# Stick-breaking scores moved to split float32r matmuls with stacked q and k operands, and the buffers, staging and semaphores around them rearranged

A Trainium2 kernel in raw Bass, reviewed for correctness before it was run.

## The reference

~~~python
import math
import jax, jax.numpy as jnp
from jax import lax
import numpy as np
D_MODEL = 1024
BATCH = 1
SEQ = 1024
DEPTH = 1
CHUNK = 64
Q_BLOCK = 128
HEAD_DIM = 64
SB_HEADS = 8
SW_HEADS = 8
SW_KV_HEADS = 2
SW_GROUP = SW_HEADS // SW_KV_HEADS
SB_WIDTH = SB_HEADS * HEAD_DIM
SW_WIDTH = SW_HEADS * HEAD_DIM
SW_KV_WIDTH = SW_KV_HEADS * HEAD_DIM
MIX_WIDTH = SB_WIDTH + SW_WIDTH
IN_WIDTH = 3 * SB_WIDTH + SW_WIDTH + 2 * SW_KV_WIDTH
IN_SPLITS = [SB_WIDTH, 2 * SB_WIDTH, 3 * SB_WIDTH, 3 * SB_WIDTH + SW_WIDTH,
             3 * SB_WIDTH + SW_WIDTH + SW_KV_WIDTH]
WINDOW = 128
WINDOW_CHUNKS = WINDOW // CHUNK
KV_SPAN = 2 * Q_BLOCK
N_BUCKETS = 32
MAX_DISTANCE = 128
N_EXPERTS = 32
TOP_K = 4
D_FF = 1024
SWIGLU_LIMIT = 7.0
SWIGLU_ALPHA = 1.702
MOE_BLOCK = 128
RMS_EPS = 1e-5
kernel_name = "hybrid_stickbreak_swa_sinks_moe_block"
def rms_norm(x, g):
    xf = x.astype(jnp.float32)
    y = xf * lax.rsqrt(jnp.mean(xf * xf, axis=-1, keepdims=True) + RMS_EPS)
    return (y * g.astype(jnp.float32)).astype(x.dtype)
def t5_bucket(rel):
    nb = N_BUCKETS // 2
    max_exact = nb // 2
    bucket = jnp.where(rel > 0, nb, 0)
    n = jnp.abs(rel)
    nf = jnp.maximum(n, 1).astype(jnp.float32)
    large = max_exact + (jnp.log(nf / max_exact) / math.log(MAX_DISTANCE / max_exact)
                         * (nb - max_exact)).astype(jnp.int32)
    large = jnp.minimum(large, nb - 1)
    return bucket + jnp.where(n < max_exact, n, large)
def stick_breaking_attention(q, k, v):
    S = q.shape[1]
    scale = HEAD_DIM ** -0.5
    outs = []
    for blk in range(S // Q_BLOCK):
        start = blk * Q_BLOCK
        end = start + Q_BLOCK
        kb, vb = k[:, :end], v[:, :end]
        z = jnp.einsum('bqhd,bkhd->bhqk', q[:, start:end], kb,
                       preferred_element_type=jnp.float32) * scale
        q_pos = start + jnp.arange(Q_BLOCK)
        k_pos = jnp.arange(end)
        strict = k_pos[None, :] < q_pos[:, None]
        log_1m = jnp.where(strict, jax.nn.log_sigmoid(-z), 0.0)
        between = lax.cumsum(log_1m, axis=3, reverse=True) - log_1m
        w = jnp.where(strict, jnp.exp(jax.nn.log_sigmoid(z) + between), 0.0)
        outs.append(jnp.einsum('bhqk,bkhd->bqhd', w.astype(v.dtype), vb))
    return jnp.concatenate(outs, axis=1)
def sliding_window_attention(q, k, v, rel_bias, sinks):
    B, S = q.shape[:2]
    nb = S // Q_BLOCK
    scale = HEAD_DIM ** -0.5
    qb = q.reshape(B, nb, Q_BLOCK, SW_KV_HEADS, SW_GROUP, HEAD_DIM)
    def band(t):
        tp = jnp.pad(t, ((0, 0), (Q_BLOCK, 0), (0, 0), (0, 0)))
        tp = tp.reshape(B, nb + 1, Q_BLOCK, SW_KV_HEADS, HEAD_DIM)
        return jnp.concatenate([tp[:, :-1], tp[:, 1:]], axis=2)
    kb, vb = band(k), band(v)
    s = jnp.einsum('bnqhgd,bnkhd->bnhgqk', qb, kb,
                   preferred_element_type=jnp.float32) * scale
    s = s + rel_bias.reshape(SW_KV_HEADS, SW_GROUP, Q_BLOCK, KV_SPAN)
    qi = jnp.arange(Q_BLOCK)
    kj = jnp.arange(KV_SPAN) - Q_BLOCK
    dchunk = qi[:, None] // CHUNK - kj[None, :] // CHUNK
    band_mask = (dchunk >= 0) & (dchunk <= WINDOW_CHUNKS)
    k_valid = (jnp.arange(nb)[:, None] * Q_BLOCK + kj[None, :]) >= 0
    mask = band_mask[None] & k_valid[:, None, :]
    s = jnp.where(mask[None, :, None, None], s, -jnp.inf)
    sink = jnp.broadcast_to(sinks.astype(jnp.float32).reshape(1, 1, SW_KV_HEADS, SW_GROUP, 1, 1),
                            s.shape[:-1] + (1,))
    p = jax.nn.softmax(jnp.concatenate([s, sink], axis=-1), axis=-1)[..., :-1]
    o = jnp.einsum('bnhgqk,bnkhd->bnqhgd', p.astype(v.dtype), vb)
    return o.reshape(B, S, SW_WIDTH)
def moe_ffn(h, w_router, b_router, w_gate_up, b_gate_up, w_down, b_down):
    B, S, D = h.shape
    T = B * S
    xt = h.reshape(T, D)
    logits = jnp.matmul(xt, w_router, preferred_element_type=jnp.float32) + b_router.astype(jnp.float32)
    top_val, top_idx = lax.top_k(logits, TOP_K)
    gates = jax.nn.softmax(top_val, axis=-1)
    A = T * TOP_K
    flat_e = top_idx.reshape(A)
    order = jnp.argsort(flat_e)
    sorted_e = flat_e[order]
    counts = jnp.bincount(flat_e, length=N_EXPERTS)
    padded = (counts + MOE_BLOCK - 1) // MOE_BLOCK * MOE_BLOCK
    start = jnp.cumsum(counts) - counts
    pend = jnp.cumsum(padded)
    pstart = pend - padded
    dest = pstart[sorted_e] + jnp.arange(A) - start[sorted_e]
    P = A + N_EXPERTS * MOE_BLOCK
    n_blocks = P // MOE_BLOCK
    xs = jnp.zeros((P, D), h.dtype).at[dest].set(xt[order // TOP_K])
    block_e = jnp.searchsorted(pend, jnp.arange(n_blocks) * MOE_BLOCK, side='right')
    block_e = jnp.minimum(block_e, N_EXPERTS - 1).astype(jnp.int32)
    def expert_block(args):
        xb, e = args
        gu = xb @ w_gate_up[e] + b_gate_up[e]
        gate = jnp.minimum(gu[:, :D_FF], SWIGLU_LIMIT)
        up = jnp.clip(gu[:, D_FF:], -SWIGLU_LIMIT, SWIGLU_LIMIT)
        act = (up + 1.0) * (gate * jax.nn.sigmoid(SWIGLU_ALPHA * gate))
        return act @ w_down[e] + b_down[e]
    ys = lax.map(expert_block, (xs.reshape(n_blocks, MOE_BLOCK, D), block_e)).reshape(P, D)
    y_assign = jnp.zeros((A, D), h.dtype).at[order].set(ys[dest])
    out = jnp.einsum('tkd,tk->td', y_assign.reshape(T, TOP_K, D), gates.astype(h.dtype))
    return out.reshape(B, S, D)
def setup_inputs(seed: int = 0) -> dict:
    key = jax.random.key(seed)
    ks = jax.random.split(key, 20)
    f32 = jnp.float32
    n = lambda k, shape, s: (jax.random.normal(k, shape, f32) * s)
    return {
        "x": n(ks[0], (BATCH, SEQ, D_MODEL), 1.0),
        "attn_norm": 1.0 + n(ks[1], (DEPTH, D_MODEL), 0.05),
        "w_in": n(ks[2], (DEPTH, D_MODEL, IN_WIDTH), D_MODEL ** -0.5),
        "b_in": n(ks[3], (DEPTH, IN_WIDTH), 0.02),
        "sb_out_norm": 1.0 + n(ks[4], (DEPTH, SB_WIDTH), 0.05),
        "sw_out_norm": 1.0 + n(ks[5], (DEPTH, SW_WIDTH), 0.05),
        "sinks": n(ks[6], (DEPTH, SW_HEADS), 0.5),
        "rel_bias_table": n(ks[7], (N_BUCKETS, SW_HEADS), 0.5),
        "w_out": n(ks[8], (DEPTH, MIX_WIDTH, D_MODEL), MIX_WIDTH ** -0.5),
        "b_out": n(ks[9], (DEPTH, D_MODEL), 0.02),
        "ffn_norm": 1.0 + n(ks[10], (DEPTH, D_MODEL), 0.05),
        "w_router": n(ks[11], (DEPTH, D_MODEL, N_EXPERTS), D_MODEL ** -0.5),
        "b_router": n(ks[12], (DEPTH, N_EXPERTS), 0.01),
        "w_gate_up": n(ks[13], (DEPTH, N_EXPERTS, D_MODEL, 2 * D_FF), D_MODEL ** -0.5),
        "b_gate_up": n(ks[14], (DEPTH, N_EXPERTS, 2 * D_FF), 0.02),
        "w_down": n(ks[15], (DEPTH, N_EXPERTS, D_FF, D_MODEL), D_FF ** -0.5),
        "b_down": n(ks[16], (DEPTH, N_EXPERTS, D_MODEL), 0.02),
        "final_norm": 1.0 + n(ks[17], (D_MODEL,), 0.05),
    }
def reference(x, attn_norm, w_in, b_in, sb_out_norm, sw_out_norm, sinks, rel_bias_table,
              w_out, b_out, ffn_norm, w_router, b_router, w_gate_up, b_gate_up, w_down, b_down,
              final_norm):
    B, S, _ = x.shape
    qi = jnp.arange(Q_BLOCK)
    kj = jnp.arange(KV_SPAN) - Q_BLOCK
    buckets = t5_bucket(kj[None, :] - qi[:, None])
    rel_bias = jnp.transpose(rel_bias_table.astype(jnp.float32)[buckets], (2, 0, 1))
    for l in range(DEPTH):
        h = rms_norm(x, attn_norm[l])
        proj = h @ w_in[l] + b_in[l]
        sb_q, sb_k, sb_v, sw_q, sw_k, sw_v = jnp.split(proj, IN_SPLITS, axis=-1)
        sb = stick_breaking_attention(sb_q.reshape(B, S, SB_HEADS, HEAD_DIM),
                                      sb_k.reshape(B, S, SB_HEADS, HEAD_DIM),
                                      sb_v.reshape(B, S, SB_HEADS, HEAD_DIM)).reshape(B, S, SB_WIDTH)
        sw = sliding_window_attention(sw_q.reshape(B, S, SW_HEADS, HEAD_DIM),
                                      sw_k.reshape(B, S, SW_KV_HEADS, HEAD_DIM),
                                      sw_v.reshape(B, S, SW_KV_HEADS, HEAD_DIM),
                                      rel_bias, sinks[l])
        mixed = jnp.concatenate([rms_norm(sb, sb_out_norm[l]), rms_norm(sw, sw_out_norm[l])], axis=-1)
        x = x + mixed @ w_out[l] + b_out[l]
        x = x + moe_ffn(rms_norm(x, ffn_norm[l]), w_router[l], b_router[l],
                        w_gate_up[l], b_gate_up[l], w_down[l], b_down[l])
    return rms_norm(x, final_norm)
_drawn_inputs = setup_inputs
def setup_inputs(seed=0):
    import zlib
    import numpy as np
    out = dict(_drawn_inputs(seed))
    spreads = {}
    factors = {'sinks': 6.489, 'b_gate_up': 6.841, 'b_down': 7.836}
    for name, (base, spread) in spreads.items():
        noise = np.random.default_rng([zlib.crc32(name.encode()), seed]).standard_normal(out[name].shape)
        drawn = base * np.exp(spread * noise) if base else spread * noise
        out[name] = __import__('jax').numpy.asarray(drawn.astype(out[name].dtype))
    for name, factor in factors.items():
        out[name] = (out[name] * factor).astype(out[name].dtype)
    return out
~~~

## The kernel before

This version passed the check below.

Parts that the change does not touch are left out, as marked.

~~~python
from contextlib import ExitStack
import numpy as np
import concourse.bass as bass
from concourse import mybir
ALU = mybir.AluOpType
ACT = mybir.ActivationFunctionType
AX = mybir.AxisListType
F32 = mybir.dt.float32
F32R = mybir.dt.float32r
BF16 = mybir.dt.bfloat16
I32 = mybir.dt.int32
U32 = mybir.dt.uint32
P = 128
D = 1024
S = 1024
KT = D // P
NT = S // P
HD = 64
NH = 8
FF = 1024
FT = FF // P
NE = 32
TOPK = 4
EXTRA = 64
ITEM = P + EXTRA
N_OVER = S * TOPK // (ITEM + 1) + 1
MAX_ITEMS = NE + N_OVER
NEG = -1.0e30
EPS = 1e-5
N_BUCKETS, MAX_DISTANCE = 32, 128
SPAN = 2 * P
REL = 384
LIMIT, ALPHA = 7.0, 1.702
LN_EXP_TABLES = 6
QK_CHUNKS, V_CHUNKS = 13, 5
CHUNKS = QK_CHUNKS + V_CHUNKS
W_SLOTS = 4
PAIRS = NH // 2
ORDER = (0, 4, 13, 1, 5, 14, 12, 2, 6, 15, 17, 3, 7, 16, 8, 9, 10, 11)
PAIR_CHUNKS = (3, 6, 10, 14)
FIRST, AHEAD = 3, (4, 4, 4, 3)
V_ORDER = (13, 14, 15, 17, 16)
HALF = 512
UNITS, RING = 3 * KT, 5
PARTS = (4, 2)
BAND = NH // 2
MIX_TURN = 2 * BAND
LAST = BAND * (NT - 1) + 20
SLOTS = (S // ITEM) * ITEM + ITEM
WORDS = 16
SLOT_LOADS = 16 * (2 + sum(PARTS))
IDX_WORDS = 1 + sum(PARTS)
C_ID, C_CAUSAL, C_TRI = 0, P, 2 * P
C_ROWS = 3 * P
C_FIRST = C_ROWS + NT * IDX_WORDS
C_HALF = C_FIRST + NE
C_RELU = C_HALF + 1
C_SILU = C_RELU + 1
C_ITEM_NO = C_SILU + 1
C_CODE = C_ITEM_NO + N_OVER
C_PICK = C_CODE + NE
CONST_COLS = C_PICK + NE
def program(nc, x, attn_norm, w_in, b_in, sb_out_norm, sw_out_norm, sinks, rel_bias_table, w_out, b_out,
# ... lines 64 to 69 left out
    h2_dram = nc.dram_tensor("h2_rows", [S + 2 * P, D], F32).ap()
    slot_dram = nc.dram_tensor("slot_rows", [NE * SLOTS, WORDS], I32).ap()
    acc_dram = nc.dram_tensor("residual_rows", [S + 2 * P, D], F32).ap()
    rel_dram = nc.dram_tensor("rel_rows", [P, NH, REL], F32).ap()
    with ExitStack() as ctx:
        base = 16512
        KB = 1024
        def at(name, shape, dtype, offset):
            return nc.alloc_sbuf_tensor_at(name, shape, dtype, offset=base + offset)
        def sem(name):
            return ctx.enter_context(nc.semaphore(name))
        cst = at("cst", [P, CONST_COLS], F32, 0)
        o = (CONST_COLS * 4 + 31) // 32 * 32
        def keep(name, shape, dtype):
            nonlocal o
            n = int(np.prod(shape[1:])) * (2 if dtype == BF16 else 4)
            t = at(name, shape, dtype, o)
            o += (n + 31) // 32 * 32
            return t
        tri_b = keep("tri_b", [P, P], BF16)
        ident_b = keep("ident_b", [P, P], BF16)
        causal_b = keep("causal_b", [P, P], BF16)
        ones_b = keep("ones_b", [P, P], BF16)
        in_bias = keep("in_bias", [P, CHUNKS], F32)
        record = keep("record", [P, NT, TOPK, WORDS], I32)
        slot_row = keep("slot_row", [P, NT, TOPK], I32)
        choice = keep("choice", [P, TOPK, NE], F32)
        codes = keep("codes", [P, NE], F32)
        code4 = keep("code4", [P, 8], F32)
        gate4 = keep("gate4", [P, TOPK], F32)
        mask_b = keep("mask_b", [P, NT, NE], BF16)
        item_tab = keep("item_tab", [P, 3 * MAX_ITEMS + 1], I32)
        cnt = keep("cnt", [P, NE], F32)
        st = keep("st", [P, 96], F32)
# ... lines 104 to 109 left out
        scat_idx = keep("scat_idx", [P, 8], I32)
        pick = keep("pick", [P, P], F32R)
        assert o <= 18 * KB, o
        R, M, W, X, Y, Z, V = (18 * KB, 114 * KB, 146 * KB, 186 * KB, 186 * KB, 194 * KB, 202 * KB)
        def kb(name, shape, dtype, k):
            return at(name, shape, dtype, k * KB)
        hT_high = kb("hT_high", [P, KT, S], F32R, 18)
        hT_low = kb("hT_low", [P, KT, S], F32R, 50)
        w_st = kb("w_st", [P, W_SLOTS, KT, P], F32, 82)
        in_high = kb("in_high", [P, 2, KT, P], F32R, 98)
        in_low = kb("in_low", [P, 2, KT, P], F32R, 106)
        qk_pair = kb("qk_pair", [P, 2, 2, S], F32, 114)
        qk_sw = kb("qk_sw", [P, 5, S], F32, 130)
        v_pair = kb("v_pair", [P, 2, NT, P], F32, 150)
        v_sw = kb("v_sw", [P, NT, P], F32, 158)
        v_t = kb("v_t", [P, 2, 512], F32, 162)
        tA = kb("tA", [P, 2, S], F32, 166)
        tB = kb("tB", [P, 2, S], F32, 174)
        wT = kb("wT", [P, 2, NT, P], F32, 182)
        o_sb = kb("o_sb", [P, NT, 512], F32, 190)
        mix_bc = kb("mix_bc", [P, 2, 512], F32, 110)
        xn = kb("xn", [P, 2, D], F32, 166)
        onehot = kb("onehot", [NE, REL], F32, 174)
        rel_tab = kb("rel_tab", [NE, NH], F32, 176)
        rel_row = kb("rel_row", [NH, REL], F32, 177)
        inb_rows = kb("inb_rows", [CHUNKS, P], F32, 179)
        xt = kb("xt", [P, 3, D], F32, 190)
        attn_bc = kb("attn_bc", [P, D], F32, 202)
        swbias = kb("swbias", [P, NH, SPAN], F32, 114)
        x2 = kb("x2", [P, 2, D], F32, 122)
        tD = kb("tD", [P, 2, 4, P], F32, 150)
# ... lines 141 to 179 left out
        GT = at("GT", [NE, S], F32, Y + 4 * KB)
# ... lines 181 to 193 left out
        bank = ctx.enter_context(nc.psum_tensor("bank", [P, 8, 512], F32))
        ident = cst[:, C_ID:C_ID + P]
        def col(k):
            return st[:, k:k + 1]
        d_const = sem("d_const")
        d_rel = sem("d_rel")
        d_rows = sem("d_rows")
        d_attn = sem("d_attn")
        d_x = [sem(f"d_x{k}") for k in range(3)]
        d_w = [sem(f"d_w{k}") for k in range(W_SLOTS)]
        d_vb = sem("d_vb")
        d_relw = sem("d_relw")
        d_swb = sem("d_swb")
        d_mix = sem("d_mix")
        d_wo = sem("d_wo")
        d_x2 = [sem(f"d_x2{k}") for k in range(2)]
        d_bout = sem("d_bout")
        d_tail = sem("d_tail")
        d_h2 = sem("d_h2")
        d_acc = [sem(f"d_acc{k}") for k in range(2)]
        d_gu = [sem(f"d_gu{k}") for k in range(KT)]
        d_dn = [sem(f"d_dn{k}") for k in range(FT // 2)]
        d_bias = sem("d_bias")
        d_gather, d_gather_over = sem("d_gather"), sem("d_gather_over")
# ... lines 218 to 223 left out
        dve_step = sem("dve_step")
        act_step = sem("act_step")
        setup_pe = sem("setup_pe")
        setup_done = sem("setup_done")
        ssq_done, var_done, rstd_done = sem("ssq_done"), sem("var_done"), sem("rstd_done")
        xn_done, xnT_ready, hT_done = sem("xn_done"), sem("xnT_ready"), sem("hT_done")
        hT_high_done = sem("hT_high_done")
        in_high_ready, in_split = sem("in_high_ready"), sem("in_split")
        v_done, o_kept = sem("v_done"), sem("o_kept")
        proj_ready, proj_done = sem("proj_ready"), sem("proj_done")
        bias_ready = sem("bias_ready")
        z_ready, ln_done, sum_done = sem("z_ready"), sem("ln_done"), sem("sum_done")
        logw_ready, w_ready = sem("logw_ready"), sem("w_ready")
        wt_psum, wt_done, o_done = sem("wt_psum"), sem("wt_done"), sem("o_done")
        o_row_done, mix_ssq, mix_var, mix_rstd, mix_ready = (
            sem("o_row_done"), sem("mix_ssq"), sem("mix_var"), sem("mix_rstd"), sem("mix_ready"))
        es_in, es_done = sem("es_in"), sem("es_done")
        wo_high_ready, wo_split = sem("wo_high_ready"), sem("wo_split")
        mix_high_ready, mix_split = sem("mix_high_ready"), sem("mix_split")
# ... lines 243 to 267 left out
        SB = len(units)
        units += [(i, j, "sw") for i in range(NT) for j in range(BAND)]
        NU = len(units)
        STEPS = NU - SB
# ... lines 272 to 300 left out
        HALF_STEPS = 3 * KT
        fill_end, halves_at, at_step = [], {}, 2 * FIRST * HALF_STEPS
        for p in range(PAIRS):
            begin = at_step
            for j in range(16):
# ... lines 306 to 309 left out
                want = begin + 2 * HALF_STEPS * first + 2 * HALF_STEPS * steps * so_far // whole
                stop = min(want, (at_step // HALF_STEPS + 1) * HALF_STEPS) if j not in (11, 15) else want
                halves_at[16 * p + j] = range(at_step // HALF_STEPS, stop // HALF_STEPS)
                at_step = stop
                fill_end.append(stop)
        assert at_step == 2 * CHUNKS * HALF_STEPS
        def v_half(n):
            c = ORDER[n // 2]
            return 2 * V_ORDER.index(c) + n % 2 if c >= QK_CHUNKS else None
        def v_halves_at(u):
            return [v_half(n) for n in halves_at.get(u, ()) if v_half(n) is not None]
        groups, first_group = [], {}
        def add_groups(key, n):
            first_group[key] = len(groups)
            for b in range(0, n, 4):
                groups.append((key, b, min(4, n - b)))
        for n in range(2 * FIRST):
            if v_half(n) is not None:
                add_groups(("v", v_half(n)), 4)
        for u in range(NU):
            for m in v_halves_at(u - 1):
# ... lines 331 to 341 left out
        def is_mix(key):
            return not isinstance(key, int) and key[0] == "mix"
        def groups_through(key):
            n = blocks(key) if isinstance(key, int) else 4
            return first_group[key] + (n + 3) // 4
# ... lines 347 to 358 left out
        def _(sp):
            def load_chunk(at):
                c, slot = ORDER[at], at % W_SLOTS
                if at >= W_SLOTS:
                    sp.wait_ge(in_split, at - W_SLOTS + 1)
                if 8 <= c < 12:
                    for half in range(2):
                        c0 = 1536 + HD * (c - 8 + 4 * half)
                        sp.dma_start(w_st[:, slot, :, HD * half:HD * half + HD],
                                     w_in[:, c0:c0 + HD].rearrange("(k p) f -> p k f", p=P)).then_inc(d_w[slot], 16)
                    return
                c0 = {12: 2048, 17: 2176}.get(c, 128 * c if c < 8 else 1024 + 128 * (c - 13))
                sp.dma_start(w_st[:, slot], w_in[:, c0:c0 + P].rearrange("(k p) f -> p k f", p=P)
                             ).then_inc(d_w[slot], 16)
            for t in range(3):
                sp.dma_start(xt[:, t], x[t * P:(t + 1) * P, :]).then_inc(d_x[t], 16)
                if t == 0:
                    sp.dma_start(cst[:], constants).then_inc(d_const, 16)
                    sp.dma_start(attn_bc[:], attn_norm.to_broadcast([P, D])).then_inc(d_attn, 16)
            small = [
# ... lines 379 to 392 left out
            for t in range(3, NT):
# ... lines 394 to 399 left out
                small = small[3:]
            load_chunk(W_SLOTS)
            sp.dma_start(slot_dram.rearrange("(e r) w -> e (r w)", e=NE),
                         empty_slots.rearrange("(a r) w -> a (r w)", a=1).to_broadcast([NE, SLOTS * WORDS])
# ... lines 404 to 406 left out
                         ).then_inc(d_relw, 16)
            sp.wait_ge(d_relw, 16)
            for c in range(W_SLOTS + 1, CHUNKS):
                load_chunk(c)
            sp.wait_ge(z_ready, 3 * SB // PAIRS)
            sp.dma_start(swbias[:], bass.AP(rel_dram.tensor, P - 1, [[NH * REL - 1, P], [REL, NH], [1, SPAN]])
                         ).then_inc(d_swb, 16)
            sp.wait_ge(proj_ready, 2 * CHUNKS)
            for k in range(2):
                sp.dma_start(wo_sb[:, 4 * k:4 * k + 4], w_out[512 * k:512 * k + 512, :]
                             .rearrange("(k p) d -> p k d", p=P)).then_inc(d_wo, 16)
            def load_gu(e, s):
                h, k = s // 4, 2 * (s % 4)
                for g in range(2):
                    c0 = FF * g + HALF * h
                    sp.dma_start(gu_w[:, h, k:k + 2, g, :], w_gate_up[e, P * k:P * k + 2 * P, c0:c0 + HALF]
                                 .rearrange("(k p) f -> p k f", p=P)).then_inc(d_gu[s], 16)
            slots = slot_dram.rearrange("(e r) w -> e r w", e=NE)
            def first_of(n):
                return sp.value_load(item_tab[0:1, bass.ds(n + 2 * MAX_ITEMS, 1)], min_val=0, max_val=SLOTS - ITEM)
# ... lines 427 to 438 left out
            def load_dn(e, q):
                sp.dma_start(dn_w[:, 2 * q:2 * q + 2, :], w_down[e, 2 * P * q:2 * P * q + 2 * P, :]
                             .rearrange("(k p) d -> p k d", p=P)).then_inc(d_dn[q], 16)
            sp.wait_ge(z_ready, SB)
            sp.wait_ge(wo_split, KT)
            sp.dma_start(mix_bc[:, 0], sb_out_norm.to_broadcast([P, 512])).then_inc(d_mix, 16)
# ... lines 445 to 465 left out
            for s in range(1, 4):
                load_gu(0, s)
            sp.wait_ge(d_record, 16 * TOPK * NT)
            load_slots(0, 0, 0)
            for s in range(4, KT):
# ... lines 471 to 513 left out
        def _(pool):
            pool.wait_ge(d_const, 16)
            def rstd(ready, n, done, dst, src):
                pool.wait_ge(ready, n)
                pool.tensor_tensor(dst, src, cst[:, C_HALF:C_HALF + 1], ALU.pow).then_inc(done, 1)
            def write_records(t):
                pool.wait_ge(record_ready, t + 1)
                if t == 0:
                    pool.wait_ge(d_empty, 16)
                for k in range(TOPK):
                    pool.indirect_dma_start(slot_dram, bass.IndirectOffsetOnAxis(
                        ap=slot_row[:, t, k:k + 1].bitcast(U32), axis=0), record[:, t, k, :], None
                        ).then_inc(d_record, 16)
            for t in range(NT):
                rstd(var_done, t + 1, rstd_done, col(16 + t), col(8 + t))
            pool.wait_ge(d_swb, 16)
            pool.wait_ge(rstd_done, NT)
            pool.memset(swbias[0:64, :, 192:256], NEG).then_inc(bias_ready, 1)
            pool.wait_ge(bias_ready, 1)
            pool.memset(swbias[64:128, :, 0:64], NEG).then_inc(bias_ready, 1)
            pool.wait_ge(bias_ready, 2)
            pool.wait_ge(d_bout, 32)
            for t in range(NT + 2):
                if t < NT:
                    for n in range(2 * t, 2 * t + 2):
                        rstd(mix_var, n + 1, mix_rstd, col(40 + n), col(24 + n))
                if t >= 2:
                    rstd(x2_var, t - 1, x2_rstd, col(64 + t - 2), col(56 + t - 2))
                if t < NT:
                    pool.wait_ge(d_x2[t % 2], 16 * (t // 2 + 1))
# ... lines 544 to 552 left out
            write_records(NT - 1)
            def own(step, ins):
                ins.then_inc(pool_step, 1)
                pool.wait_ge(pool_step, step)
# ... lines 557 to 563 left out
            def gather(n, step, n_tok):
# ... lines 565 to 577 left out
                pool.nop()
            def add_rows(src, k, parts):
                pool.indirect_dma_start(acc_dram.rearrange("r (q d) -> (r q) d", q=parts), bass.IndirectOffsetOnAxis(
                    ap=scat_idx[:, k:k + 1].bitcast(U32), axis=0), src[:, 0:D // parts], None,
# ... lines 582 to 634 left out
        def _(pe):
# ... lines 636 to 646 left out
            pe.wait_ge(d_rel, 32)
            pe.matmul(bank[0:NH, 7, 0:REL], rel_tab[:], onehot[:], start=True, stop=True).then_inc(setup_pe, 1)
            pe.wait_ge(d_rows, 16 * 6)
            pe.transpose(bank[:, 3, 0:CHUNKS], inb_rows[:], cst[0:CHUNKS, C_ID:C_ID + CHUNKS]
                         ).then_inc(setup_pe, 1)
            pe.wait_ge(setup_done, 2)
            def project_steps(begin, end):
                for step in range(begin, end):
                    c, half, r = step // (2 * HALF_STEPS), step // HALF_STEPS % 2, step % HALF_STEPS
                    n, k = 2 * c + half, r // 3
                    if r == 0:
                        if half == 0:
                            pe.wait_ge(in_split, c + 1)
                        if c == 0:
                            pe.wait_ge(hT_done, 8 + 8 * half)
                        early = n < 2 * FIRST
                        if n >= 1 + early:
                            pe.wait_ge(proj_done, n - early)
                    w_h, w_l = in_high[:, c % 2, k, :], in_low[:, c % 2, k, :]
                    cols = slice(512 * half, 512 * half + 512)
# ... lines 667 to 676 left out
                    else:
                        pe.wait_ge(wt_done, n)
            def turn(key):
                n = blocks(key) if isinstance(key, int) else 4
                if isinstance(key, int):
                    pe.wait_ge(w_ready, key + 1)
                    src = tB[:, key % 2, :] if key < SB else tC[:, key % 2, :]
                elif key[0] == "v":
                    pe.wait_ge(proj_done, 2 * ORDER.index(V_ORDER[key[1] // 2]) + key[1] % 2 + 1)
                    src = v_t[:, key[1] % 2]
                else:
                    pe.wait_ge(mix_ready, 2 * key[1] + key[2] + 1)
                    src = o_row[:, key[1] % 2, key[2], :]
                for b in range(n):
                    g = first_group[key] + b // 4
                    if b % 4 == 0:
                        wait_group(g)
                    mm = pe.transpose(bank[:, 4 + g % 2, P * (b % 4):P * (b % 4) + P], src[:, P * b:P * b + P], ident)
                    if b % 4 == 3 or b == n - 1:
                        mm.then_inc(wt_psum, 1)
            def scores(u):
                i, h, kind = units[u]
                if prev[u] >= 0:
                    pe.wait_ge(logw_ready, prev[u] + 1)
                cols, out_z = blocks(u) * P, z(u)
                if kind == "sw":
                    if u == SB:
                        pe.wait_ge(proj_done, 2 * CHUNKS)
                    k0, n = max(i - 1, 0) * P, cols // 2
                    rows = slice(HD * (h // 2), HD * (h // 2) + HD)
                    for a in range(2):
                        mm = pe.matmul(out_z[:, n * a:n * a + n], qk_sw[rows, 2 * (h % 2) + a, i * P:i * P + P],
                                       qk_sw[rows, 4, k0:k0 + n], start=True, stop=True)
                    mm.then_inc(z_ready, 1)
                    return
                p = h // 2
                if u % 16 == 0:
                    pe.wait_ge(proj_done, 2 * PAIR_CHUNKS[p])
                q, k, r0 = qk_pair[:, p % 2, 0], qk_pair[:, p % 2, 1], HD * (h % 2)
                for c0 in range(0, cols, 512):
                    n = min(512, cols - c0)
                    pe.matmul(out_z[:, c0:c0 + n], q[r0:r0 + HD, i * P:i * P + P],
                              k[r0:r0 + HD, c0:c0 + n], start=True, stop=c0 + n < cols)
                pe.matmul(out_z[:, P * i:P * i + P], ident_b[:], causal_b[:], start=False, stop=True).then_inc(z_ready, 1)
            def values(u):
                i, h, kind = units[u]
                pe.wait_ge(wt_done, emptied_through(u))
                if kind == "sw":
                    if u == SB:
                        pe.wait_ge(o_kept, SB // 2)
                    if h == 0 and i >= 1:
                        pe.wait_ge(o_row_done, i)
                    n = blocks(u) // 2
                    for a in range(2):
                        c0, k0 = HD * (2 * h + a), HD * (h // 2)
                        for b in range(n):
                            mm = pe.matmul(bank[:, 6, c0:c0 + HD], tD[:, u % 2, n * a + b, :],
                                           v_sw[:, i - n + 1 + b, k0:k0 + HD], start=(b == 0), stop=(b == n - 1))
                    mm.then_inc(o_done, 1)
                    return
                n = blocks(u)
                p, j, c0 = h // 2, u // 2, HD * (h % 2)
                if u % 16 == 0:
                    pe.wait_ge(v_done, 2 * (V_ORDER.index(QK_CHUNKS + p) + 1))
                if u % 2 == 0 and j >= 1:
                    pe.wait_ge(o_kept, j)
# ... lines 743 to 879 left out
            def turn_hidden(i, h):
# ... lines 881 to 883 left out
                mm.then_inc(actT_psum, 1)
            def down(i, js):
                for j in js:
                    u = 2 * KT + j
# ... lines 888 to 986 left out
        def _(act):
# ... lines 988 to 999 left out
                act.sem_inc(ssq_done, 1)
            def in_high_part(c):
                act.wait_ge(d_w[c % W_SLOTS], 16 * sum(2 if 8 <= ORDER[k] < 12 else 1 for k in range(c % W_SLOTS, c + 1, W_SLOTS)))
                if c >= 2:
                    act.wait_ge(proj_ready, 2 * c - 2)
                act.copy(in_high[:, c % 2], w_st[:, c % W_SLOTS]).then_inc(in_high_ready, 1)
            def projected(n):
                c, half = ORDER[n // 2], n % 2
                act.wait_ge(proj_ready, n + 1)
                m = v_half(n)
                if m is not None:
                    if m >= 2:
                        act.wait_ge(wt_psum, groups_through(("v", m - 2)))
                    dst = v_t[:, m % 2]
                else:
                    if c < 8:
                        p = c % 4
                        if p >= 2:
                            act.wait_ge(z_ready, 16 * (p - 1))
                        dst = qk_pair[:, p % 2, c // 4]
                    else:
                        dst = qk_sw[:, c - 8]
                    dst = dst[:, 512 * half:512 * half + 512]
                query = c < 4 or 8 <= c < 12
                act.activation(dst, bank[:, proj_bank(n), :], ACT.Identity, bias=in_bias[:, c:c + 1],
                               scale=HD ** -0.5 if query else 1.0).then_inc(proj_done, 1)
                if half == 1 and n // 2 + 2 < CHUNKS:
                    in_high_part(n // 2 + 2)
            def empty(key):
                n = blocks(key) if isinstance(key, int) else 4
                for b in range(0, n, 4):
                    g = first_group[key] + b // 4
                    w = min(4, n - b)
                    act.wait_ge(wt_psum, g + 1)
                    src = bank[:, 4 + g % 2, 0:w * P].rearrange("p (k t) -> p k t", k=w)
                    if not isinstance(key, int):
                        m = key[1]
# ... lines 1037 to 1040 left out
                    else:
                        if b == 0 and key >= 2:
                            act.wait_ge(o_done, key - 1)
                        dst = wT[:, key % 2, b:b + w, :] if key < SB else tD[:, key % 2, 0:w, :]
                    act.copy(dst, src).then_inc(wt_done, 1)
                    if not isinstance(key, int):
                        act.sem_inc(v_done, 1)
# ... lines 1048 to 1065 left out
            def softplus_tail(u):
                a = tA[:, u % 2, 0:blocks(u) * P]
                act.wait_ge(z_ready, u + 1)
                if u >= 2:
                    act.wait_ge(sum_done, u - 1)
# ... lines 1071 to 1117 left out
            def h2_turned(t, g):
                act.wait_ge(h2T_psum, 2 * t + g + 1)
                if g == 0 and t >= 1:
                    act.wait_ge(lg_ready, t)
                act.copy(h2T[:, 4 * g:4 * g + 4, :], bank[:, 7, :].rearrange("p (k t) -> p k t", k=4)
# ... lines 1123 to 1126 left out
            def mix_high_part(t, part):
                g = first_group[("mix", t, part)]
                act.wait_ge(wt_psum, g + 1)
                if t >= 2:
                    act.wait_ge(op_ready, t - 1)
                act.copy(mix_high[:, t % 2, 4 * part:4 * part + 4, :], bank[:, 4 + g % 2, :].rearrange("p (k t) -> p k t", k=4)
                         ).then_inc(mix_high_ready, 1)
            def out_stage(step):
                if step < 4:
                    if step == 0:
                        act.wait_ge(d_wo, 32)
                    for k in range(2 * step, 2 * step + 2):
                        act.copy(wo_high[:, k], wo_sb[:, k]).then_inc(wo_high_ready, 1)
                t = tile_at(step, BAND)
                if t is not None:
                    sink_term(t)
                t = tile_at(step, 5)
                if t is not None:
                    mix_square(t, 0)
                t = tile_at(step, 6)
# ... lines 1147 to 1184 left out
            def high_part(i, us):
                for u in us:
# ... lines 1187 to 1192 left out
                    act.wait_ge(unit_used, UNITS * i + slot_free(u))
                    act.copy(w_high[:, u % RING, :], src).then_inc(high_ready, 1)
            slot_gate = slot_in[:].bitcast(F32)
            def gated_rows(n, n_tok):
# ... lines 1197 to 1292 left out
        def _(dve):
            steps = [0]
            def chain(ins):
                steps[0] += 1
                ins.then_inc(dve_step, 1)
                dve.wait_ge(dve_step, steps[0])
            dve.wait_ge(d_const, 16)
            dve.memset(ones_b[:], 1.0)
            dve.memset(wrt[:, KT:KT + 2], 0.0)
            dve.tensor_copy(tri_b[:], cst[:, C_TRI:C_TRI + P])
            dve.tensor_copy(ident_b[:], ident)
            dve.tensor_copy(causal_b[:], cst[:, C_CAUSAL:C_CAUSAL + P])
            def variance(ssq, n, width, dst, src, done):
                dve.wait_ge(ssq, n)
                dve.tensor_scalar(dst, src, 1.0 / width, EPS, ALU.mult, ALU.add).then_inc(done, 1)
            dve.wait_ge(d_attn, 16)
            variance(ssq_done, 1, D, col(8), col(0), var_done)
            def hT_low_part(t):
                for g in range(2):
                    dve.wait_ge(hT_high_done, 2 * t + g + 1)
                    ks, cols = slice(4 * g, 4 * g + 4), slice(P * t, P * t + P)
                    dve.tensor_tensor(hT_low[:, ks, cols], bank[:, 4 + g, :].rearrange("p (k t) -> p k t", k=4),
                                      hT_high[:, ks, cols], ALU.subtract).then_inc(hT_done, 1)
            def in_low_part(c):
                dve.wait_ge(in_high_ready, c + 1)
                dve.tensor_tensor(in_low[:, c % 2], w_st[:, c % W_SLOTS], in_high[:, c % 2], ALU.subtract
                                  ).then_inc(in_split, 1)
            for t in range(NT):
# ... lines 1321 to 1330 left out
            hT_low_part(NT - 1)
            dve.wait_ge(setup_pe, 1)
            dve.tensor_copy(rel_row[:], bank[0:NH, 7, 0:REL]).then_inc(setup_done, 1)
            dve.wait_ge(setup_pe, 2)
            dve.memset(pick[:].bitcast(F32), 0.0)
            chain(dve.tensor_copy(in_bias[:], bank[:, 3, 0:CHUNKS]))
            dve.tensor_scalar(in_bias[:, 0:4], in_bias[:, 0:4], HD ** -0.5, None, ALU.mult)
            chain(dve.tensor_scalar(in_bias[:, 8:12], in_bias[:, 8:12], HD ** -0.5, None, ALU.mult))
            dve.sem_inc(setup_done, 1)
            for c in range(1, FIRST + 2):
                in_low_part(c)
            dve.memset(slot_in[:], 0)
            chain(dve.memset(record[:], 0))
            index_words = record[:].rearrange("p t k (w g) -> p t k w g", g=2)[:, :, :, 0:IDX_WORDS, 0]
            token_rows = cst[:, C_ROWS:C_ROWS + NT * IDX_WORDS].rearrange("p (t w) -> p t w", t=NT)
            for k in range(TOPK):
                chain(dve.tensor_copy(index_words[:, :, k, :], token_rows))
            dve.wait_ge(d_vb, 48)
            dve.wait_ge(d_relw, 16)
            def stick(u):
                n = blocks(u) * P
                ta, tb = tA[:, u % 2, 0:n], tB[:, u % 2, 0:n]
                dve.wait_ge(ln_done, u + 1)
                chain(dve.scalar_tensor_tensor(ta, z(u), 0.0, ta, ALU.max, ALU.add))
                if u >= 2:
                    dve.wait_ge(wt_psum, groups_through(u - 2))
                dve.tensor_tensor_scan(tb[:, ::-1], ta[:, ::-1], ta[:, ::-1], 0.0, ALU.add, ALU.max).then_inc(sum_done, 1)
                dve.wait_ge(sum_done, u + 1)
                dve.tensor_tensor(tb, z(u), tb, ALU.subtract).then_inc(logw_ready, 1)
            def keep_out(j):
                dve.wait_ge(o_done, 2 * j + 2)
                p, i = j // NT, j % NT
                dve.tensor_copy(o_sb[:, i, P * p:P * p + P], bank[:, 6, 0:P]).then_inc(o_kept, 1)
            def band(u):
                i, j, _ = units[u]
                n = blocks(u) * P // 2
                dve.wait_ge(z_ready, u + 1)
                if u == SB:
                    dve.wait_ge(bias_ready, 2)
                    dve.wait_ge(v_done, 2 * V_CHUNKS)
                if u >= SB + 2:
                    dve.wait_ge(wt_psum, groups_through(u - 2))
                for a in range(2):
                    h, cols = 2 * j + a, slice(n * a, n * a + n)
# ... lines 1375 to 1382 left out
            def sw_rows(i):
# ... lines 1384 to 1388 left out
                if i >= 2:
                    dve.wait_ge(wt_psum, groups_through(("mix", i - 2, 1)))
                dve.tensor_tensor(o_row[:, i % 2, 1].rearrange("p (h d) -> p h d", h=NH),
                                  bank[:, 6, :].rearrange("p (h d) -> p h d", h=NH),
                                  sw_den[:, 3].unsqueeze(2).to_broadcast([P, NH, HD]), ALU.mult
                                  ).then_inc(o_row_done, 1)
            def mix_variance(i, part):
                n = 2 * i + part
                variance(mix_ssq, n + 1, 512, col(24 + n), col(24 + n), mix_var)
            def mix_rows(i, part):
                n = 2 * i + part
                dve.wait_ge(mix_rstd, n + 1)
                if n == 0:
                    dve.wait_ge(d_mix, 32)
                if i >= 2 and part == 0:
                    dve.wait_ge(wt_psum, groups_through(("mix", i - 2, 0)))
                src = o_row[:, i % 2, 1] if part else o_sb[:, i]
                dve.scalar_tensor_tensor(o_row[:, i % 2, part], src, col(40 + n), mix_bc[:, part],
                                         ALU.mult, ALU.mult).then_inc(mix_ready, 1)
            for u in range(SB):
                for n in halves_at.get(u - 2, ()):
                    if n % 2 == 1 and n // 2 + 2 < CHUNKS:
                        in_low_part(n // 2 + 2)
                stick(u)
                if u >= 4 and u % 2 == 0:
                    keep_out(u // 2 - 2)
            def residual(t):
                dve.wait_ge(op_ready, t + 1)
                dve.wait_ge(xb_ready, t + 1)
                rows = x2[:, t % 2].rearrange("p (h d) -> p h d", h=2)
                dve.tensor_tensor(rows, bank[:, 2:4, :], rows, ALU.add).then_inc(x2_ready, 1)
# ... lines 1420 to 1467 left out
            def mix_low_part(t, part):
# ... lines 1469 to 1471 left out
                dve.tensor_tensor(mix_low[:, t % 2, ks, :], bank[:, 4 + g % 2, :].rearrange("p (k t) -> p k t", k=4),
                                  mix_high[:, t % 2, ks, :], ALU.subtract).then_inc(mix_split, 1)
            def out_stage(step):
                if step == 0:
                    keep_out(SB // 2 - 1)
                if step < 4:
                    for k in range(2 * step, 2 * step + 2):
                        dve.wait_ge(wo_high_ready, k + 1)
                        dve.tensor_tensor(wo_low[:, k], wo_sb[:, k], wo_high[:, k], ALU.subtract).then_inc(wo_split, 1)
                t = tile_at(step, 20)
                if t is not None:
# ... lines 1483 to 1506 left out
                    x2_variance(t)
                t = tile_at(step, 15)
                if t is not None:
                    normed(t)
                t = tile_at(step, 18)
                if t is not None:
                    routing(t)
            keep_out(SB // 2 - 2)
            band(SB)
            for u in range(SB, NU):
                if u + 1 < NU:
                    band(u + 1)
                out_stage(u - SB)
            for step in range(STEPS, LAST + 1):
                out_stage(step)
            dve.wait_ge(rank_ready, NT + 1)
            chain(dve.tensor_copy(cnt[:], bank[:, 6, 0:NE]))
            dve.memset(item_tab[:], 0)
            chain(dve.tensor_scalar(first_n[:], cnt[:], float(ITEM), None, ALU.min))
            dve.tensor_copy(item_tab[:, 0:NE], cst[:, C_CODE:C_CODE + NE])
            chain(dve.tensor_copy(item_tab[:, MAX_ITEMS:MAX_ITEMS + NE], first_n[:]))
            dve.sem_inc(tables_ready, 1)
# ... lines 1529 to 1557 left out
            def x_low_part(n):
                for b in range(2):
                    dve.wait_ge(x_high_ready, 2 * n + (b + 1))
                    ks = slice(4 * b, 4 * b + 4)
                    dve.tensor_tensor(x_low[:, ks, :], bank[:, 1 + 2 * b, :].rearrange("p (k t) -> p k t", k=4),
                                      x_high[:, ks, :], ALU.subtract).then_inc(x_split, 1)
            further_items()
            dve.memset(bias_hl[2 * NE:P, :].bitcast(F32), 0.0)
# ... lines 1566 to 1570 left out
            OWN = 2
            start = steps[0]
            with dve.Fori(0, n_items) as i:
                n_tok = dve.value_load(item_tab[0:1, bass.ds(i + MAX_ITEMS, 1)], min_val=0, max_val=ITEM)
                done = [0]
                def own(ins):
                    done[0] += 1
                    ins.then_inc(dve_step, 1)
# ... lines 1579 to 1592 left out
                def act_low_part(h):
                    dve.wait_ge(act_high_ready, 2 * i + h + 1)
                    ks = slice(4 * h, 4 * h + 4)
                    dve.tensor_tensor(act_low[:, ks, :], bank[:, 2 * h, :].rearrange("p (k t) -> p k t", k=4),
                                      act_high[:, ks, :], ALU.subtract).then_inc(act_split, 1)
                def over_rows(parts):
                    n = FF // parts
# ... lines 1600 to 1677 left out
_INS = ["x", "attn_norm", "w_in", "b_in", "sb_out_norm", "sw_out_norm", "sinks", "rel_bias_table", "w_out", "b_out",
        "ffn_norm", "w_router", "b_router", "w_gate_up", "b_gate_up", "w_down", "b_down", "final_norm"]
def kernel(**inputs):
# ... lines 1681 to 1687 left out
    args = [nc.dram_tensor(n, a.shape, mybir.dt.from_np(a.dtype), kind="ExternalInput").ap() for n, a in arrays.items()]
    args.append(nc.dram_tensor("out_0", (1, S, D), F32, kind="ExternalOutput").ap())
# ... lines 1690 to 1693 left out
~~~

## The change

The change replaces the full-fp32 q·k product of the stick-breaking heads with float32r matmuls that use all 128 rows of the PE array. k is stored as a high half and a low half stacked on the two partition halves. q is stored as a duplicated high part plus a low part over zeros, so two matmuls yield high·high, high·low and low·high. To find the space, the weight ring shrinks to two slots, k shares the staging buffer with v, `q_stack` borrows the memory of `record`, and the second half of the `w_out` load waits for the last score. GpSimd builds the q parts per unit and VectorE builds the k parts per projected half.

~~~diff
--- before.py
+++ after.py
@@ -33,12 +33,11 @@
 LIMIT, ALPHA = 7.0, 1.702
 LN_EXP_TABLES = 6
 QK_CHUNKS, V_CHUNKS = 13, 5
 CHUNKS = QK_CHUNKS + V_CHUNKS
-W_SLOTS = 4
+W_SLOTS = 2
 PAIRS = NH // 2
 ORDER = (0, 4, 13, 1, 5, 14, 12, 2, 6, 15, 17, 3, 7, 16, 8, 9, 10, 11)
-PAIR_CHUNKS = (3, 6, 10, 14)
 FIRST, AHEAD = 3, (4, 4, 4, 3)
 V_ORDER = (13, 14, 15, 17, 16)
 HALF = 512
 UNITS, RING = 3 * KT, 5
@@ -90,8 +89,9 @@
         ident_b = keep("ident_b", [P, P], BF16)
         causal_b = keep("causal_b", [P, P], BF16)
         ones_b = keep("ones_b", [P, P], BF16)
         in_bias = keep("in_bias", [P, CHUNKS], F32)
+        record_at = o
         record = keep("record", [P, NT, TOPK, WORDS], I32)
         slot_row = keep("slot_row", [P, NT, TOPK], I32)
         choice = keep("choice", [P, TOPK, NE], F32)
         codes = keep("codes", [P, NE], F32)
@@ -115,15 +115,17 @@
             return at(name, shape, dtype, k * KB)
         hT_high = kb("hT_high", [P, KT, S], F32R, 18)
         hT_low = kb("hT_low", [P, KT, S], F32R, 50)
         w_st = kb("w_st", [P, W_SLOTS, KT, P], F32, 82)
-        in_high = kb("in_high", [P, 2, KT, P], F32R, 98)
-        in_low = kb("in_low", [P, 2, KT, P], F32R, 106)
-        qk_pair = kb("qk_pair", [P, 2, 2, S], F32, 114)
+        in_high = kb("in_high", [P, 2, KT, P], F32R, 90)
+        in_low = kb("in_low", [P, 2, KT, P], F32R, 98)
+        k_stack = [kb("k_stack0", [P, 2, S], F32R, 114), kb("k_stack1", [P, 2, S], F32R, 106)]
+        q_pair = kb("q_pair", [P, 2, S], F32, 122)
+        q_stack = at("q_stack", [P, 2, 2, P], F32R, record_at)
         qk_sw = kb("qk_sw", [P, 5, S], F32, 130)
         v_pair = kb("v_pair", [P, 2, NT, P], F32, 150)
         v_sw = kb("v_sw", [P, NT, P], F32, 158)
-        v_t = kb("v_t", [P, 2, 512], F32, 162)
+        staged = kb("staged", [P, 2, 512], F32, 162)
         tA = kb("tA", [P, 2, S], F32, 166)
         tB = kb("tB", [P, 2, S], F32, 174)
         wT = kb("wT", [P, 2, NT, P], F32, 182)
         o_sb = kb("o_sb", [P, NT, 512], F32, 190)
@@ -204,9 +206,9 @@
         d_vb = sem("d_vb")
         d_relw = sem("d_relw")
         d_swb = sem("d_swb")
         d_mix = sem("d_mix")
-        d_wo = sem("d_wo")
+        d_wo = [sem(f"d_wo{k}") for k in range(2)]
         d_x2 = [sem(f"d_x2{k}") for k in range(2)]
         d_bout = sem("d_bout")
         d_tail = sem("d_tail")
         d_h2 = sem("d_h2")
@@ -229,8 +231,10 @@
         xn_done, xnT_ready, hT_done = sem("xn_done"), sem("xnT_ready"), sem("hT_done")
         hT_high_done = sem("hT_high_done")
         in_high_ready, in_split = sem("in_high_ready"), sem("in_split")
         v_done, o_kept = sem("v_done"), sem("o_kept")
+        q_clear, k_split = sem("q_clear"), sem("k_split")
+        q_high_ready, q_split = sem("q_high_ready"), sem("q_split")
         proj_ready, proj_done = sem("proj_ready"), sem("proj_done")
         bias_ready = sem("bias_ready")
         z_ready, ln_done, sum_done = sem("z_ready"), sem("ln_done"), sem("sum_done")
         logw_ready, w_ready = sem("logw_ready"), sem("w_ready")
@@ -315,8 +319,14 @@
         assert at_step == 2 * CHUNKS * HALF_STEPS
         def v_half(n):
             c = ORDER[n // 2]
             return 2 * V_ORDER.index(c) + n % 2 if c >= QK_CHUNKS else None
+        def k_half(n):
+            c = ORDER[n // 2]
+            return 2 * (c - 4) + n % 2 if 4 <= c < 8 else None
+        staged_halves = [n for n in range(2 * CHUNKS) if v_half(n) is not None or k_half(n) is not None]
+        def staging(n):
+            return staged[:, staged_halves.index(n) % 2]
         def v_halves_at(u):
             return [v_half(n) for n in halves_at.get(u, ()) if v_half(n) is not None]
         groups, first_group = [], {}
         def add_groups(key, n):
@@ -412,10 +422,12 @@
             sp.dma_start(swbias[:], bass.AP(rel_dram.tensor, P - 1, [[NH * REL - 1, P], [REL, NH], [1, SPAN]])
                          ).then_inc(d_swb, 16)
             sp.wait_ge(proj_ready, 2 * CHUNKS)
             for k in range(2):
+                if k:
+                    sp.wait_ge(z_ready, SB)
                 sp.dma_start(wo_sb[:, 4 * k:4 * k + 4], w_out[512 * k:512 * k + 512, :]
-                             .rearrange("(k p) d -> p k d", p=P)).then_inc(d_wo, 16)
+                             .rearrange("(k p) d -> p k d", p=P)).then_inc(d_wo[k], 16)
             def load_gu(e, s):
                 h, k = s // 4, 2 * (s % 4)
                 for g in range(2):
                     c0 = FF * g + HALF * h
@@ -525,14 +537,33 @@
                         ap=slot_row[:, t, k:k + 1].bitcast(U32), axis=0), record[:, t, k, :], None
                         ).then_inc(d_record, 16)
             for t in range(NT):
                 rstd(var_done, t + 1, rstd_done, col(16 + t), col(8 + t))
-            pool.wait_ge(d_swb, 16)
+            def band_edges():
+                pool.wait_ge(d_swb, 16)
+                pool.memset(swbias[0:64, :, 192:256], NEG).then_inc(bias_ready, 1)
+                pool.wait_ge(bias_ready, 1)
+                pool.memset(swbias[64:128, :, 0:64], NEG).then_inc(bias_ready, 1)
+                pool.wait_ge(bias_ready, 2)
+            def q_parts(u):
+                i, h, _ = units[u]
+                p, a = h // 2, h % 2
+                own, other = slice(HD * a, HD * a + HD), slice(HD - HD * a, P - HD * a)
+                if i % 4 == 0 and a == 0:
+                    pool.wait_ge(proj_done, 2 * ORDER.index(p) + i // 4 + 1)
+                if u >= 2:
+                    pool.wait_ge(z_ready, u - 1)
+                raw = q_pair[own, p % 2, P * i:P * i + P]
+                pool.tensor_copy(q_stack[own, a, 0], raw)
+                pool.tensor_copy(q_stack[other, a, 0], raw).then_inc(q_high_ready, 1)
+                pool.wait_ge(q_high_ready, u + 1)
+                pool.tensor_tensor(q_stack[own, a, 1], raw, q_stack[own, a, 0], ALU.subtract).then_inc(q_split, 1)
             pool.wait_ge(rstd_done, NT)
-            pool.memset(swbias[0:64, :, 192:256], NEG).then_inc(bias_ready, 1)
-            pool.wait_ge(bias_ready, 1)
-            pool.memset(swbias[64:128, :, 0:64], NEG).then_inc(bias_ready, 1)
-            pool.wait_ge(bias_ready, 2)
+            pool.wait_ge(q_clear, 1)
+            for u in range(SB):
+                q_parts(u)
+                if u == 3 * SB // PAIRS + 6:
+                    band_edges()
             pool.wait_ge(d_bout, 32)
             for t in range(NT + 2):
                 if t < NT:
                     for n in range(2 * t, 2 * t + 2):
@@ -682,9 +713,9 @@
                     pe.wait_ge(w_ready, key + 1)
                     src = tB[:, key % 2, :] if key < SB else tC[:, key % 2, :]
                 elif key[0] == "v":
                     pe.wait_ge(proj_done, 2 * ORDER.index(V_ORDER[key[1] // 2]) + key[1] % 2 + 1)
-                    src = v_t[:, key[1] % 2]
+                    src = staging(2 * ORDER.index(V_ORDER[key[1] // 2]) + key[1] % 2)
                 else:
                     pe.wait_ge(mix_ready, 2 * key[1] + key[2] + 1)
                     src = o_row[:, key[1] % 2, key[2], :]
                 for b in range(n):
@@ -710,14 +741,15 @@
                     mm.then_inc(z_ready, 1)
                     return
                 p = h // 2
                 if u % 16 == 0:
-                    pe.wait_ge(proj_done, 2 * PAIR_CHUNKS[p])
-                q, k, r0 = qk_pair[:, p % 2, 0], qk_pair[:, p % 2, 1], HD * (h % 2)
+                    pe.wait_ge(k_split, 2 * p + 2)
+                pe.wait_ge(q_split, u + 1)
+                q, k = q_stack[:, h % 2], k_stack[p % 2][:, h % 2]
                 for c0 in range(0, cols, 512):
                     n = min(512, cols - c0)
-                    pe.matmul(out_z[:, c0:c0 + n], q[r0:r0 + HD, i * P:i * P + P],
-                              k[r0:r0 + HD, c0:c0 + n], start=True, stop=c0 + n < cols)
+                    pe.matmul(out_z[:, c0:c0 + n], q[:, 0], k[:, c0:c0 + n], start=True, stop=False)
+                    pe.matmul(out_z[:, c0:c0 + n], q[:, 1], k[:, c0:c0 + n], start=False, stop=c0 + n < cols)
                 pe.matmul(out_z[:, P * i:P * i + P], ident_b[:], causal_b[:], start=False, stop=True).then_inc(z_ready, 1)
             def values(u):
                 i, h, kind = units[u]
                 pe.wait_ge(wt_done, emptied_through(u))
@@ -1005,19 +1037,22 @@
                 act.copy(in_high[:, c % 2], w_st[:, c % W_SLOTS]).then_inc(in_high_ready, 1)
             def projected(n):
                 c, half = ORDER[n // 2], n % 2
                 act.wait_ge(proj_ready, n + 1)
-                m = v_half(n)
-                if m is not None:
-                    if m >= 2:
-                        act.wait_ge(wt_psum, groups_through(("v", m - 2)))
-                    dst = v_t[:, m % 2]
+                if n in staged_halves:
+                    at = staged_halves.index(n)
+                    if at >= 2:
+                        held = staged_halves[at - 2]
+                        if k_half(held) is not None:
+                            act.wait_ge(k_split, k_half(held) + 1)
+                        else:
+                            act.wait_ge(wt_psum, groups_through(("v", v_half(held))))
+                    dst = staging(n)
                 else:
-                    if c < 8:
-                        p = c % 4
-                        if p >= 2:
-                            act.wait_ge(z_ready, 16 * (p - 1))
-                        dst = qk_pair[:, p % 2, c // 4]
+                    if c < 4:
+                        if c >= 2:
+                            act.wait_ge(q_split, 16 * (c - 1))
+                        dst = q_pair[:, c % 2]
                     else:
                         dst = qk_sw[:, c - 8]
                     dst = dst[:, 512 * half:512 * half + 512]
                 query = c < 4 or 8 <= c < 12
@@ -1132,10 +1167,10 @@
                 act.copy(mix_high[:, t % 2, 4 * part:4 * part + 4, :], bank[:, 4 + g % 2, :].rearrange("p (k t) -> p k t", k=4)
                          ).then_inc(mix_high_ready, 1)
             def out_stage(step):
                 if step < 4:
-                    if step == 0:
-                        act.wait_ge(d_wo, 32)
+                    if step % 2 == 0:
+                        act.wait_ge(d_wo[step // 2], 16)
                     for k in range(2 * step, 2 * step + 2):
                         act.copy(wo_high[:, k], wo_sb[:, k]).then_inc(wo_high_ready, 1)
                 t = tile_at(step, BAND)
                 if t is not None:
@@ -1298,8 +1333,9 @@
                 dve.wait_ge(dve_step, steps[0])
             dve.wait_ge(d_const, 16)
             dve.memset(ones_b[:], 1.0)
             dve.memset(wrt[:, KT:KT + 2], 0.0)
+            dve.memset(q_stack[:].bitcast(F32), 0.0).then_inc(q_clear, 1)
             dve.tensor_copy(tri_b[:], cst[:, C_TRI:C_TRI + P])
             dve.tensor_copy(ident_b[:], ident)
             dve.tensor_copy(causal_b[:], cst[:, C_CAUSAL:C_CAUSAL + P])
             def variance(ssq, n, width, dst, src, done):
@@ -1336,16 +1372,26 @@
             chain(dve.tensor_copy(in_bias[:], bank[:, 3, 0:CHUNKS]))
             dve.tensor_scalar(in_bias[:, 0:4], in_bias[:, 0:4], HD ** -0.5, None, ALU.mult)
             chain(dve.tensor_scalar(in_bias[:, 8:12], in_bias[:, 8:12], HD ** -0.5, None, ALU.mult))
             dve.sem_inc(setup_done, 1)
+            def k_parts(n):
+                p, half = k_half(n) // 2, n % 2
+                raw, dst, cols = staging(n), k_stack[p % 2], slice(512 * half, 512 * half + 512)
+                up, down = slice(0, HD), slice(HD, P)
+                dve.wait_ge(proj_done, n + 1)
+                if p >= 2:
+                    dve.wait_ge(z_ready, 16 * (p - 1))
+                dve.tensor_copy(dst[up, 0, cols], raw[up])
+                chain(dve.tensor_copy(dst[down, 1, cols], raw[down]))
+                dve.tensor_tensor(dst[down, 0, cols], raw[up], dst[up, 0, cols], ALU.subtract)
+                dve.tensor_tensor(dst[up, 1, cols], raw[down], dst[down, 1, cols], ALU.subtract).then_inc(k_split, 1)
             for c in range(1, FIRST + 2):
                 in_low_part(c)
+                if c == 2:
+                    for n in range(2 * FIRST):
+                        if k_half(n) is not None:
+                            k_parts(n)
             dve.memset(slot_in[:], 0)
-            chain(dve.memset(record[:], 0))
-            index_words = record[:].rearrange("p t k (w g) -> p t k w g", g=2)[:, :, :, 0:IDX_WORDS, 0]
-            token_rows = cst[:, C_ROWS:C_ROWS + NT * IDX_WORDS].rearrange("p (t w) -> p t w", t=NT)
-            for k in range(TOPK):
-                chain(dve.tensor_copy(index_words[:, :, k, :], token_rows))
             dve.wait_ge(d_vb, 48)
             dve.wait_ge(d_relw, 16)
             def stick(u):
                 n = blocks(u) * P
@@ -1406,8 +1452,10 @@
                 dve.scalar_tensor_tensor(o_row[:, i % 2, part], src, col(40 + n), mix_bc[:, part],
                                          ALU.mult, ALU.mult).then_inc(mix_ready, 1)
             for u in range(SB):
                 for n in halves_at.get(u - 2, ()):
+                    if k_half(n) is not None:
+                        k_parts(n)
                     if n % 2 == 1 and n // 2 + 2 < CHUNKS:
                         in_low_part(n // 2 + 2)
                 stick(u)
                 if u >= 4 and u % 2 == 0:
@@ -1512,8 +1560,13 @@
                 if t is not None:
                     routing(t)
             keep_out(SB // 2 - 2)
             band(SB)
+            chain(dve.memset(record[:], 0))
+            index_words = record[:].rearrange("p t k (w g) -> p t k w g", g=2)[:, :, :, 0:IDX_WORDS, 0]
+            token_rows = cst[:, C_ROWS:C_ROWS + NT * IDX_WORDS].rearrange("p (t w) -> p t w", t=NT)
+            for k in range(TOPK):
+                chain(dve.tensor_copy(index_words[:, :, k, :], token_rows))
             for u in range(SB, NU):
                 if u + 1 < NU:
                     band(u + 1)
                 out_stage(u - SB)
~~~

## The check

The check is the build for the chip, then a run in the instruction-level simulator with its race detector on. The run must end, and the outputs must be finite and agree with the reference within bounds. The ways it can end:

A. it passes
B. a data race: two accesses to the same memory (SBUF, PSUM or DRAM) that nothing orders, a PSUM bank conflict among them
C. a semaphore race: a wait that different increments can meet, or an increment or clear that is not ordered with a wait and can change what the wait sees
D. deadlock or hang: instructions wait on each other for ever, whether the build finds the cycle, the simulator stops, or the run times out
E. NaN or inf turns up in an output or on the way
F. wrong values: finite, but they differ from the reference by more than the check allows
G. a read of memory that was never written or still holds another tile's data, or an access out of bounds
H. the build refuses the kernel: no space, an operand or instruction that the hardware rules do not allow, or a check of the builder such as low-precision accumulation
I. the chip stops the program with an error

## The review, before the run

**Layout.** In KB: `w_st` 82–90, `in_high` 90–98, `in_low` 98–106, `k_stack1` 106–114, `k_stack0` 114–122, `q_pair` 122–130. These do not overlap. `q_stack` is 2·2·128·4 = 2048 bytes, and `record` is 8·4·16·4 = 2048 bytes, so the alias fits exactly.

**Aliases over time.**
- `swbias` lands on `k_stack0` after `z_ready` ≥ 48, when pairs 0 and 2 are scored.
- `mix_bc` and the second half of `wo_sb` (taken to sit at 82–114) both wait for `z_ready` ≥ SB, so pair 3 has finished with `k_stack1`.
- The first half of `wo_sb` covers only `w_st` and `in_high`, which are dead at `proj_ready` ≥ 36.
- `record` is now cleared after `band(SB)`, which waits for `z_ready` ≥ SB+1. That covers PE's last read of `q_stack`, and through `q_split` the last Pool access as well. `routing` comes later in the same stream.

**q path.** `q_parts(u)` waits for `z_ready` ≥ u−1, so unit u−2, the previous user of the same head parity, has been read. PE waits for `q_split` ≥ u+1. The first copy has no increment. The wait on the second copy covers it, because each Pool core works in order and completion joins all eight. The Trainium skill's "GPSIMD Engine Reference" asks for such a wait only when a core reads what another core wrote. The zeros in `q_stack[other, a, 1]` reach PE through `q_clear`, then Pool, then `q_split`. ACT refills `q_pair` for c = 2 and 3 only after `q_split` ≥ 16 and ≥ 32. Pool's `proj_done` targets are 1, 2 for pair 0 and 7, 8 for pair 1, matching `ORDER`.

**k path.** Staged halves are 2,3,4,5,8,9,10,11,16–21,24–27, so the slot equals n % 2. `k_half` runs 0..7 in projection order, so `k_split` ≥ 2p+2 means both halves of pair p. Rewriting a `k_stack` for p ≥ 2 waits for `z_ready` ≥ 16(p−1). In `k_parts`, `chain` separates the high copies from the subtractions. Both inputs of each subtraction start in one quadrant, as "VectorE: DVE Perf Modes" in the Trainium skill wants. Only the output moves to the other half.

**Start-up order.** DVE runs `in_low_part(1)`, `in_low_part(2)`, `k_parts(2)`, `k_parts(3)`, `in_low_part(3)`. ACT runs projected(2), projected(3), `in_high_part(3)`, then projected(4), which waits for `k_split` ≥ 1. `load_chunk(3)` needs `in_split` ≥ 2 and `d_relw`, both available earlier. There is no cycle.

**Least trusted: the steady-state loop.** projected(10) waits for `k_parts(8)`, which DVE runs two units after that half ends. The schedule normally ends at most one half per unit, so DVE then needs only sticks of earlier units. PE's `turn` and ACT's log and exp for those are already issued. j = 11 and j = 15 may end more than one half, and the exact ACT and PE loop order is not visible.

**Weight ring.** `load_chunk(at)` waits for `in_split` ≥ at−1, which is exactly the split of chunk at−2. ACT's `d_w` total is written in terms of `W_SLOTS`, with one load in flight per slot.

**Pool and SP.** `band_edges` follows unit 54. SP's `swbias` load needs only `z_ready` ≥ 48 and `in_split` ≥ 16, so Pool cannot block it. `d_wo[k]` counts 16 each, and ACT waits at steps 0 and 2 for rows 0–3 and 4–7.

**PSUM and numerics.** Each bank gets start=True, then start=False, then the causal add in the last bank. The dropped term is low·low, the same scheme the projections use. The memset through `bitcast(F32)` follows `pick`. Float32r output from Pool, and its copy across partition halves, have no visible precedent and leave some build risk.

A 0.76, B 0.06, C 0.02, D 0.07, E 0.01, F 0.03, G 0.01, H 0.03, I 0.01.

Forecast: A

## The result

The version passed the check. It also gave the right result on a Trainium2 chip.

## Why

**q parts.** `q_stack` has one slot per head parity. Pool refills unit u's slot only after `pool.wait_ge(z_ready, u - 1)`, so unit u−2 has been scored. PE reads it only after `pe.wait_ge(q_split, u + 1)`. The copy without an increment is followed by a copy that increments `q_high_ready`, and the subtraction waits on that. Waiting for `z_ready` ≥ u−2 would let Pool overwrite a slot PE may still be reading (not run).

**k parts at start-up.** `projected(4)` reuses half 2's staging slot and waits for `k_split` ≥ 1. ACT reaches `in_high_part(4)` only at the end of `projected(5)`. DVE runs `k_parts(2)` and `k_parts(3)` after `in_low_part(2)`, so both come ahead of `in_low_part(4)`. With the k work placed after the whole `for c in range(1, FIRST + 2):` loop, DVE would wait in `in_low_part(4)`, ahead of `k_parts(2)`. ACT would wait in `projected(4)`, ahead of `in_high_part(4)`. Each would hold what the other needs: a deadlock (not run).

**k parts in the steady loop.** DVE handles the halves of unit u−2 before `stick(u)`, so it lags by two units, while `scores(16p)` waits for `k_split` ≥ 2p+2. `ORDER` puts chunk 5 at position 4, chunk 6 at 8 and chunk 7 at 12. If `FIRST, AHEAD = 3, (4, 4, 4, 3)` means windows of positions 3–6, 7–10 and 11–14, each k chunk comes second of four and leaves that slack. A k half that ended only at the window's last unit would be split at DVE's `stick` of 16p+1, behind `stick(16p)`, which needs the scores PE is holding back: another deadlock (not run). The exact unit of each half depends on left-out lines. The run shows the schedule finishes.

**Shared staging.** The sixteen staged halves before 26 and 27, and those two, come in pairs, so the slot is n % 2. `projected` looks at what the slot held two staged halves earlier. It waits on `k_split` if that was k and on `wt_psum` if it was v. Keeping only the v wait would let ACT overwrite a k half before DVE had split it (not run).

**Borrowed memory.** `q_stack` and `record` are both 2048 bytes per partition at the same address. The clear of `record` now follows `band(SB)`, which waits for `z_ready` ≥ 65, so every stick-breaking score is done. Left at its old place it would have wiped or raced with the q parts (not run). `q_pair` shares 122–130 KB with `x2`. Pool's last read of `q_pair` precedes `q_split` 64, hence `z_ready` 64. SP waits for that count at `w_out`'s second half; the `x2` loads themselves are left out. The same wait guards `mix_bc` over `k_stack1`.

**Counts.** With two slots, `load_chunk(at)` waits for `in_split` ≥ at−1, the split of chunk at−2. `d_wo` became one semaphore per half. A single one waited at 16 could be met by increments of either load if both were in flight.

**Numbers.** The first matmul gives high·high plus high·low of k. The second gives low·high over zeros. The one product left out is low·low. Each PSUM bank opens with `start=True`, and the rest add.

**Not settled.** The full ACT and PE loops, the address of `wo_sb`, the x2 loads and the size of the numerical margin are not shown.

## On a chip

A simulator pass alone may leave open timing-dependent effects of silicon. Pool cores running ahead of one another and the Vector hang on inputs in different quadrants are both described in the Trainium skill ("GPSIMD Engine Reference", "VectorE: DVE Perf Modes"). By the code, the Pool subtraction waits on `q_high_ready`, and the new VectorE subtractions start both inputs in one quadrant. The chip run also gave the right result, though its margins are not shown.

## The review in hindsight

The forecast was right. The deciding step was the start-up trace, "DVE runs `in_low_part(1)`, `in_low_part(2)`, `k_parts(2)`, `k_parts(3)`, `in_low_part(3)`", set against ACT's `projected(4)`. It compared two engines in program order and found no cycle. The work on `record`, checked against `band(SB)` and `z_ready` ≥ SB+1, was equally sound.

There are two real gaps. "so `k_split` ≥ 2p+2 means both halves of pair p" checks the count but not that DVE, two units behind, reaches it before PE needs it at unit 16p. The place of the k chunks in `ORDER` is the line to read for that. The list of aliases also leaves out `x2` at 122 KB, which lies over the new `q_pair`, whose reader is now Pool instead of PE.

Its doubt about the steady-state loop was fair, as the deciding lines are left out. The build risk it saw in float32r output from Pool did not materialise.

## What to carry to other kernels

When preparation of an operand moves to another engine, check both the semaphore count and that the preparing engine reaches that increment, in its own program order, before anything that needs what the waiting engine is holding back behind that wait. When a staging buffer gains a second kind of user, make each refill wait on whichever reader held the slot before. When memory is lent between phases, list every tensor at those addresses and name the wait that ends the earlier use. Give each DMA in flight its own semaphore if its completion is waited for separately, as the Trainium skill's "DMA: Bandwidth & Descriptors" advises.
